# A change to a kernel

A Trainium2 kernel in raw Bass. Each change is traced through the code before it is run; then its result is given, and at the end why.

## The inputs

From the reference program:

~~~python
D_MODEL = 1024
BATCH = 1
SEQ = 256
DEPTH = 2
CTX_LEN = 256
GRID_W = 64
HEAD_DIM = 64
N_Q_HEADS = 8
N_KV_HEADS = 2
GQA_GROUP = N_Q_HEADS // N_KV_HEADS
Q_WIDTH = N_Q_HEADS * HEAD_DIM
KV_WIDTH = N_KV_HEADS * HEAD_DIM
CONV_WIDTH = D_MODEL - Q_WIDTH
CONV_KERNEL = 31
IN_COLS = Q_WIDTH + 2 * KV_WIDTH + 2 * CONV_WIDTH
Q_BLOCK = 128
ROPE_THETA = 10000.0
ATTN_SCALE = HEAD_DIM ** -0.5
PEER_HEADS = 8
PEER_KEYS = 128
PEER_N = PEER_KEYS * PEER_KEYS
PEER_QDIM = 128
PEER_HALF = PEER_QDIM // 2
PEER_TOPK = 16
PEER_CHUNK = 128
EPS = 1e-6
DEPTH_2 = 1
D_MIX = D_MODEL
D_ATTN = D_MIX // 2
N_Q_HEADS_2 = D_ATTN // HEAD_DIM
Q_PER_KV = N_Q_HEADS_2 // N_KV_HEADS
WINDOW = 128
BLOCK = WINDOW
D_SSM = D_MIX - D_ATTN
SSM_GROUP = 16
N_SSM_GROUPS = D_SSM // SSM_GROUP
STATE = 64
D_KV = N_KV_HEADS * HEAD_DIM
D_IN = D_ATTN + 2 * D_KV + D_SSM
D_FF = ((8 * D_MODEL // 3 + 127) // 128) * 128
N_MOD = 9
_drawn_inputs = setup_inputs
def setup_inputs(seed=0):
    out = dict(first_inputs(seed))
    for name, value in second_inputs(seed + 1).items():
        if name != "x":
            out[name + "_2"] = value
    return out
def setup_inputs(seed=0):
    import zlib
    import numpy as np
    out = dict(_drawn_inputs(seed))
    spreads = {}
    factors = {'q_gain': 8.0,
     'k_gain': 8.0,
     'conv_b': 3.409,
     'ln_g': 4.512,
     'ln_b': 4.835,
     'beta_attn': 4.75,
     'beta_conv': 4.914,
     'final_g': 2.85,
     'g_pre_ff1_2': 5.216,
     'g_post_ff1_2': 7.48,
     'g_pre_mix_2': 3.383,
     'g_post_mix_2': 12.21,
     'attn_sinks_2': 16.012,
     'ssm_a_re_2': 64.0,
     'ssm_a_im_2': 36.12,
     'ssm_log_step_2': 44.72,
     'ssm_b_re_2': 51.664,
     'ssm_b_im_2': 58.36,
     'ssm_c_re_2': 57.12,
     'ssm_c_im_2': 53.408,
     'ssm_b_glu_2': 39.808,
     'g_attn_out_2': 23.726,
     'g_ssm_out_2': 26.055,
     'g_pre_ff2_2': 5.677,
     'g_post_ff2_2': 26.998}
    for name, (base, spread) in spreads.items():
        noise = np.random.default_rng([zlib.crc32(name.encode()), seed]).standard_normal(out[name].shape)
        drawn = base * np.exp(spread * noise) if base else spread * noise
        out[name] = __import__('jax').numpy.asarray(drawn.astype(out[name].dtype))
    for name, factor in factors.items():
        out[name] = (out[name] * factor).astype(out[name].dtype)
    return out
~~~

## The kernel

This version passes the check below. Parts that the changes do not touch are left out, as marked.

~~~python
from contextlib import ExitStack
import numpy as np
import concourse.bass as bass
from concourse import mybir
F32 = mybir.dt.float32
F32R = mybir.dt.float32r
U32 = mybir.dt.uint32
ALU = mybir.AluOpType
ACT = mybir.ActivationFunctionType
AX = mybir.AxisListType
M_, AD, SU = ALU.mult, ALU.add, ALU.subtract
RING = 4
# ... lines 13 to 49 left out
FILLS = ((6, 10, 14, 3), (14, 25, 24, 4))
AHEAD_STEPS = {"pe": (4, 4), "act": (0, 3)}
# ... lines 52 to 54 left out
def _u_turns(l):
    fill_a, fill_b, fill_c, fill_w = FILLS[l]
    search, rest = 4 * fill_a + 2 * fill_b, 3 * fill_c
    tiles, step = [], 0
# ... lines 59 to 74 left out
def _plain_tiles():
    fill_a, fill_b, fill_c, fill_w = FILLS[1]
    search, made, begin = 4 * fill_a + 2 * fill_b, set(), 0
# ... lines 78 to 96 left out
    def after(self, *labels):
        self.n += self.by
        self.note(*labels)
        return self.sem
# ... lines 101 to 107 left out
        self.values, self.bank, self.slot, self.freed, self.buffer, self.low = {}, {}, {}, {}, {}, {}
# ... lines 109 to 111 left out
        self.engine, self.met = engine, {}
# ... lines 113 to 125 left out
        self.area, self.at = area, base
# ... lines 127 to 139 left out
class Attention:
# ... lines 141 to 152 left out
    def keys(self, n):
        g, _, _, qt = self.todo[n]
        return self.groups[g][1][qt]
    def width(self, n):
        return 128 * len(self.keys(n))
# ... lines 158 to 163 left out
class Memory:
# ... lines 165 to 270 left out
        b.at = Attention(("first", l), b.q, b.kk, b.vtok, groups, Lay(self.area, lay.at))
# ... lines 272 to 277 left out
    def peer(self, l):
# ... lines 279 to 312 left out
        b.keys = lay.take(1024).rearrange("p (h k) -> p h k", h=8)
        b.hx = lay.take(1024)
        b.qT = lay.take(8 * b.T).rearrange("p (t k q) -> p t k q", k=8, q=128)
# ... lines 316 to 319 left out
        if l == 0:
            self.u_rows[0] += [b.qT[:, t].rearrange("p k q -> p (k q)") for t in range(2)]
# ... lines 322 to 324 left out
        at = lay.at - 8 * D
# ... lines 326 to 391 left out
def sync_program(e, M):
# ... lines 393 to 405 left out
    def columns(name, weights, c0, cols=256):
# ... lines 407 to 427 left out
    def peer(l):
# ... lines 429 to 432 left out
        load(("keys", l), A["keysT"][l], 1024)
# ... lines 434 to 469 left out
def tensor_program(e, M):
# ... lines 471 to 476 left out
    def bank(label, reader, among=None):
        if among is None:
            while turn[0] % 8 in kept:
                turn[0] += 1
            b = turn[0] % 8
            turn[0] += 1
        else:
            n = own.get(among, 0)
            own[among] = n + 1
            b = among[n % len(among)]
        if evacuated[b] is not None:
            w.wait_ge(*evacuated[b])
        evacuated[b] = reader
        book.bank[label] = b
        return M.PS[b]
# ... lines 492 to 553 left out
        made = []
# ... lines 555 to 566 left out
        made = chunks(order, width)
# ... lines 568 to 590 left out
    def attend(a, side=lambda: None):
        outs = {}
        def scores(n):
            g, i, kv, qt = a.todo[n]
            base, N, k0, q0 = 64 * kv, a.width(n), 128 * a.keys(n)[0], a.groups[g][0] + 128 * qt
# ... lines 596 to 605 left out
        def values(n):
# ... lines 607 to 616 left out
            else:
                for qt, keys in enumerate(tiles):
                    ins = products(o[base:base + 64, 128 * qt:128 * qt + 128],
                                   [(a.vtok[:, kc, base:base + 64], PT[:, j, 128 * qt:128 * qt + 128])
                                    for j, kc in enumerate(keys)])
# ... lines 622 to 710 left out
        out_unit(0, 2)
        out_unit(0, 3)
        squares(("mg", l, 1), 4, Tq, lambda k: M.ACC[:, k, 0:Tq])
        out_unit(1, 0)
        roots(("mg", l, 1), b.roots[2], Tq, ("row", l, 1), act)
        for u in range(1, 4):
            out_unit(1, u)
    def peer(l):
        b = M.peers[l]
        T, HR, D = b.T, b.HR, b.D
        mods(1)
        squares(("peer", l), 8, T, lambda k: M.ACC[:, k, 0:T])
        mods(1)
        roots(("peer", l), b.rstd, T, ("g", ("peer", l), 7))
        mods(1, flush=l == 1)
        ready = ("low", "h", ("peer", l), 7)
        project(("pq", l), W4, 1024, T, HR, lambda k: ("low", "h", ("peer", l), k), lambda m: (act, ("pj", ("pq", l), m)),
                n_first=2)
        for i in range(2):
            w.wait_ge(dve, ("h", ("peer", l), 4 * i + 3))
            o = bank(("hx", l, i), (act, ("hx", l, i)))
            transposes(o, [M.ACC[:, 4 * i + k, 0:128] for k in range(4)]).then_inc(pe.after(("hx", l, i)), 1)
        def u_plain(a, steps):
            w.wait_ge(act, ("hX", l))
            w.wait_ge(*M.here(("U", l, a // 2)))
            o = bank(("pu", l, a), (act, ("gelu", l, a)))
            kept.add(book.bank[("pu", l, a)])
            v = M.u_tile(l, a).rearrange("p (k m) -> p k m", k=8)
            for n in range(steps):
                if n == 1 and not plain(l, a - 1):
                    u_sum(a - 1)
                for k in range(8 * n // steps, 8 * (n + 1) // steps):
                    ins = e.matmul(o[:, 0:D], v[:, k, :], b.hX[:, k, :], start=(k == 0), stop=(k == 7))
                if n == steps - 1:
                    ins.then_inc(pe.after(("pu", l, a), ("pa", l, a)), 1)
                    book.freed.setdefault(("U", l, a // 2), {})["pe"] = ("pu", l, a)
                yield
            kept.discard(book.bank[("pu", l, a)])
        def u_product(a, steps):
            name = ("u", l, a)
            w.wait_ge(dve, ready)
            w.wait_ge(*M.low(name))
            o = bank(("pu", l, a), (act, ("gelu", l, a)))
            kept.add(book.bank[("pu", l, a)])
            v = M.tile(name)
            if l == 0:
                pairs = M.three(lambda s, k: v[s][:, k, :], lambda s, k: HR[:, s, k, b.first:T], range(8))
            else:
                pairs = [(v[s][:, k, :], HR[:, :, k, b.first:T] if s == 0 else HR[:, 0, k, b.first:T])
                         for k in range(8) for s in range(2)]
            last = len(pairs) - 1
            for n in range(steps):
                if l == 1 and n == 1 and a >= 1 and not plain(l, a - 1):
                    u_sum(a - 1)
                for m in range(len(pairs) * n // steps, len(pairs) * (n + 1) // steps):
                    width = D if l == 0 or m % 2 == 1 else 2 * D
                    ins = e.matmul(o[:, 0:width], pairs[m][0], pairs[m][1], start=(m == 0), stop=(l == 0 and m == last),
                                   skip_group_check=l == 1)
                if n == steps - 1:
                    ins.then_inc(pe.after(("pu", l, a), ("used", name)), 1)
                yield
            if l == 0:
                kept.discard(book.bank[("pu", l, a)])
        def u_sum(a):
            w.wait_ge(act, ("part", l, a))
            e.matmul(M.PS[book.bank[("pu", l, a)]][:, 0:D], b.ident_r, b.part_r[a % 2], start=False, stop=True,
                     skip_group_check=True).then_inc(pe.after(("pa", l, a)), 1)
            kept.discard(book.bank[("pu", l, a)])
        def early():
            for a in range(128):
                yield from u_plain(a, 4) if plain(l, a) else u_product(a, 4)
                yield
            if l == 1:
                u_sum(127)
        fill_a, fill_b, fill_c, fill_w = FILLS[l]
        filling = early()
        def fill(n):
            for _ in range(n):
                next(filling, None)
        w.wait_ge(act, ("pj", ("pq", l), 7))
        w.wait_ge(act, ("keys", l))
        quad = early_steps = 0
        for t in range(T // 128):
# ... lines 794 to 800 stand in the diff
                fill(fill_a - (early_steps if h4 == 0 else 0))
            fill(2 * fill_b)
            fill(2 * fill_c)
            if 128 * (t + 1) <= b.first:
                continue
            early_steps = AHEAD_STEPS["pe"][l]
            fill(early_steps)
            w.wait_ge(dve, ("ww", l, t))
            o = bank(("ti", l, t), (act, ("it", l, t)))
            transposes(o, (b.I1, b.I2, b.WW)).then_inc(pe.after(("ti", l, t)), 1)
            fill(fill_c)
            for _ in range(min(128, 128 * (t + 1) - b.first) // 4):
                half = quad % 2
                w.wait_ge(dve, ("oh", l, quad))
                w.wait_ge(act, ("oh", l, quad))
                o = bank(("ow", l, quad), (act, ("stage", l, quad)))
                for j in range(4):
                    ins = e.matmul(o[:, 128 * j:128 * j + 128], b.OH[:, half, 0, j, :], b.OH[:, half, 1, j, :],
                                   start=True, stop=True)
                ins.then_inc(pe.after(("ow", l, quad)), 1)
                quad += 1
                fill(fill_w)
        for _ in filling:
            pass
        pe.note(("chosen", l))
        if l == 0:
            for tb in range(D // 128):
                for half in range(2):
                    bank(("y", l, tb, half), (act if half == 0 else dve, ("yout", l, tb, half)), (2 * tb + half,))
            for a in range(128):
                name, x = ("v", l, a), M.AG[(a + 2) % 4]
                v = M.SR[book.buffer.get(name, 0)]
                w.wait_ge(*M.low(name))
                w.wait_ge(dve, ("alow", l, a))
                for tb in range(D // 128):
                    for r, c in ((0, 0), (0, 1), (1, 0)):
                        for half in range(2):
                            ins = e.matmul(M.PS[2 * tb + half][:, :], x[:, r, 128 * tb:128 * tb + 128],
                                           v[:, c, 512 * half:512 * half + 512], start=(a == 0 and (r, c) == (0, 0)),
                                           stop=(a == 127 and (r, c) == (1, 0)), skip_group_check=True)
                    if a == 127:
                        ins.then_inc(pe.after(("y", l, tb), ("used", name), ("vused", l, a)), 1)
                if a < 127:
                    ins.then_inc(pe.after(("used", name), ("vused", l, a)), 1)
            for m in range(8):
                o = bank(("yt", l, m), (dve, ("xp", l, m)), (m,))
                for tb in range(D // 128):
                    w.wait_ge(act if m < 4 else dve, ("yout", l, tb, m // 4))
                w.wait_ge(dve, ("vrow", l, 127))
                transposes(o, [y[:, 128 * m:128 * m + 128] for y in [b.sum] + b.Y]).then_inc(
                    pe.after(("yt", l, m)), 1)
        else:
            for m in range(8):
                bank(("yt", l, m), (dve, ("xp", l, m)), (m,))
            for a in range(128):
                name, x = ("v", l, a), M.AG[(a + 2) % 4]
                v = M.SR[book.buffer.get(name, 0)]
                w.wait_ge(*M.low(name))
                w.wait_ge(dve, ("alow", l, a))
                if a == 127:
                    w.wait_ge(dve, ("vrow", l, b.first - 1))
                for m in range(8):
                    e.matmul(M.PS[m][:, b.first:T + D], v[:, 0, 128 * m:128 * m + 128], x[:, :, 0:D], start=(a == 0),
                             stop=False, skip_group_check=True)
                    ins = e.matmul(M.PS[m][:, b.first:T], v[:, 1, 128 * m:128 * m + 128], x[:, 0, 0:D], start=False,
                                   stop=False, skip_group_check=True)
                    if a == 127:
                        n = b.first
                        for h in range(128 // n):
                            ins = e.matmul(M.PS[m][:, 0:n], b.sum[:, 128 * m:128 * m + 128],
                                           M.c("ident")[:, n * h:n * h + n], start=False, stop=False,
                                           skip_group_check=True)
                        ins.then_inc(pe.after(("yparts", l, m)), 1)
                if a < 127:
                    ins.then_inc(pe.after(("used", name), ("vused", l, a)), 1)
            pe.note(("used", ("v", l, 127)), ("vused", l, 127))
            for m in range(8):
                w.wait_ge(act, ("ylow", l, m))
                e.matmul(M.PS[m][:, b.first:T], b.ident_r, b.last_r[m], start=False, stop=True,
                         skip_group_check=True).then_inc(pe.after(("yt", l, m)), 1)
        pe.note(("end", "peer", l))
    def feed_forward(n):
        squares(("ff", n), 8, 256, lambda k: M.ACC[:, k, 0:256])
        roots(("ff", n), M.frstd, 256, ("g", ("ff", n), 7))
        made = [(wname, 2 * c + i) for wname, c, i in gate_up()]
# ... lines 886 to 1038 left out
def scalar_program(e, M):
# ... lines 1040 to 1042 left out
    tiles = [0]
# ... lines 1044 to 1070 left out
                e.copy(M.mrow[:, 256 * (k % 2):256 * (k % 2) + 256], ps(("row", k))[:, 0:256]).then_inc(
                    act.after(("mrow", k)), 1)
# ... lines 1073 to 1118 left out
        made = chunks(order, width)
# ... lines 1120 to 1266 left out
    def peer(l):
# ... lines 1268 to 1272 left out
        def take_q(m):
            w.wait_ge(pe, ("pj", ("pq", l), m))
            e.copy(b.qT[:, :, m, :], ps(("pj", ("pq", l), m))[:, 0:T].rearrange("p (t q) -> p t q", q=128)).then_inc(
# ... lines 1276 to 1284 left out
        w.wait_ge(*M.here(("keys", l)))
        e.copy(b.keys, M.slot(("keys", l), 1024).rearrange("p (h k) -> p h k", h=8)).then_inc(act.after(("keys", l)), 1)
        book.freed.setdefault(("keys", l), {})["act"] = ("keys", l)
# ... lines 1288 to 1325 left out
        def gelu(a):
            w.wait_ge(pe, ("pu", l, a) if l == 0 else ("pa", l, a))
            x = b.GS[a % b.ngs]
            if a >= 128 - KEPT[l]:
                x = b.kept[a + KEPT[l] - 128]
                w.wait_ge(pe, ("rt", l, T // 128 - 1, 3))
# ... lines 1332 to 1337 left out
        fill_a, fill_b, fill_c, fill_w = FILLS[l]
        filling = early()
        def fill(n):
            for _ in range(n):
                next(filling, None)
# ... lines 1343 to 1356 left out
        quad = early_steps = 0
        for t in range(T // 128):
            fill(4 * fill_a + 2 * fill_b - early_steps)
            w.wait_ge(dve, ("wsub", l, t))
            e.activation(b.WW, b.WW, ACT.Exp).then_inc(act.after(("wexp", l, t)), 1)
            fill(2 * fill_c)
            if 128 * (t + 1) <= b.first:
                continue
            early_steps = AHEAD_STEPS["act"][l]
            fill(early_steps)
# ... lines 1367 to 1373 left out
            fill(fill_c)
            one_hot(quad)
            blocks = (128 - lo) // 16
            for tb in range(blocks):
                n_st = t0 // 16 + tb
                sv = b.stage[n_st % 2].rearrange("p (a t) -> p a t", t=16)
                for qd in range(4):
# ... lines 1381 to 1390 left out
                    fill(fill_w)
# ... lines 1392 to 1423 left out
        made = [(wname, c, i) for wname, c, i in gate_up()]
# ... lines 1425 to 1545 left out
def vector_program(e, M):
# ... lines 1547 to 1633 left out
        made = chunks(order, width)
# ... lines 1635 to 1750 left out
            w.wait_ge(act, ("high", "y", l, 4 * h + k))
            stt(HR[:, 1, 4 * h + k, 0:Tq], b.half(h, k), b.beta(h, k), HR[:, 0, 4 * h + k, 0:Tq].bitcast(F32), M_, SU,
                ("low", "y", l, 4 * h + k))
        def take_out(h, u):
            w.wait_ge(act, ("row", l, h))
            made = (2 * u, 2 * u + 1)
            for m in made:
                w.wait_ge(pe, ("po", l, h, m))
                if (h, m) >= (0, 2):
                    w.wait_ge(dve, ("xq", l, *((h, m - 2) if m >= 2 else (0, 6 + m))))
                for s, (a, z) in b.streams:
                    stt(b.part[m % 2][:, a:z], ps(("po", l, h, m))[:, a:z], M.MOD[l][:, 16 + m, s:s + 1],
                        b.rows[h][:, a:z], M_, M_, ("po", l, h, m))
            for m in made:
                w.wait_ge(dve, ("po", l, h, m))
                tt(M.XT[:, m, 0:Tq], M.XT[:, m, 0:Tq], b.part[m % 2], AD, ("xq", l, h, m), ("xo", l, m))
        attend(b.at, side)
        for _ in tap:
            pass
        mods(1)
        mu = b.tmps[0][:, 0:Tq]
        w.wait_ge(pe, ("mu", l))
        ts(mu, ps(("mu", l))[:, 0:Tq], 1.0 / 512, None, M_, None, ("mu", l))
        last()
        for k in range(4):
            tt(b.y[:, k, 0:Tq], b.y[:, k, 0:Tq], mu, SU, ("mean", l, k))
        for k in range(3):
            part_low(0, k)
        out_low(0, 0)
        part_low(0, 3)
        out_low(0, 1)
        inverse(("mg", l, 0), b.roots[1], Tq)
        out_low(0, 2)
        inverse(("ln", l), b.roots[0], Tq)
        take_out(0, 0)
        r = roots(("ln", l))
        for k in range(4):
            stt(b.y[:, k, 0:Tq], b.y[:, k, 0:Tq], M.v(f"ln_g{l}", k), r[:, 0:Tq], M_, M_, ("lng", l, k))
        out_low(0, 3)
        take_out(0, 1)
        for k in range(4):
            part_low(1, k)
        take_out(0, 2)
        out_low(1, 0)
        inverse(("mg", l, 1), b.roots[2], Tq)
        take_out(0, 3)
        out_low(1, 1)
        for u in range(4):
            if u + 2 < 4:
                out_low(1, u + 2)
            take_out(1, u)
    def best16(sets, step):
        found, replaced, second = [], [], []
        for S, W, top, at in sets:
            e.max(top[:, 0:8], S).then_inc(dve.after(), 1)
            found.append(dve.n)
        step(0)
        for (S, W, top, at), n in zip(sets, found):
            w.wait_ge(dve, n)
            e.match_replace(W, top[:, 0:8], S, -3.0e38).then_inc(dve.after(), 1)
            replaced.append(dve.n)
        step(1)
        for S, W, top, at in sets:
            e.max_index(at[:, 0:8], top[:, 0:8], S).then_inc(dve.after(), 1)
        step(2)
        for (S, W, top, at), n in zip(sets, replaced):
            w.wait_ge(dve, n)
            e.max(top[:, 8:16], W).then_inc(dve.after(), 1)
            second.append(dve.n)
        step(3)
        for (S, W, top, at), n in zip(sets, second):
            w.wait_ge(dve, n)
            e.max_index(at[:, 8:16], top[:, 8:16], W).then_inc(dve.after(), 1)
    def choose(l, t, fill, fill_a, fill_b, fill_c):
        b = M.peers[l]
        tsv = b.TS.rearrange("p (h c) r -> p h c r", c=2)
        tiv = b.TIf.rearrange("p (h c) r -> p h c r", c=2)
        for h4 in range(4):
            o = ps(("rt", l, t, h4))
            w.wait_ge(pe, ("rt", l, t, h4))
# ... lines 1831 to 1837 stand in the diff
            fill(spread(fill_a, 5)[4], False)
        last()
        e.tensor_copy(b.TIf, b.TI).then_inc(dve.after(), 1)
        bs = b.BS.rearrange("p (h r) -> p h r", r=16)
        bj = b.BJ.bitcast(U32).rearrange("p (h r) -> p h r", r=16)
        cv = b.cand.rearrange("p (h x) -> p h x", h=8)
        for r, (i0, ni, nj) in enumerate(PAIRS):
            tt(cv[:, :, 16 * r:16 * r + ni * nj].rearrange("p h (a b) -> p h a b", a=ni),
               tsv[:, :, 0, i0:i0 + ni].unsqueeze(3).to_broadcast([128, 8, ni, nj]),
               tsv[:, :, 1, 0:nj].unsqueeze(2).to_broadcast([128, 8, ni, nj]), AD)
        last()
        for h0 in (0, 4):
            best16([(cv[:, h0 + j, 0:WIDTH], b.SW[j][:, 0:WIDTH], bs[:, h0 + j, :], bj[:, h0 + j, :]) for j in range(4)],
                   lambda i: fill(spread(fill_b, 5)[i], False))
            fill(spread(fill_b, 5)[4], False)
            last()
        place, row, low4 = b.BJ.bitcast(U32), b.R2.bitcast(U32), b.R2f.bitcast(U32)
        ts(b.R1.bitcast(U32), place, 1920, 19, ALU.bitwise_or, ALU.logical_shift_left)
        ts(row, place, 4, None, ALU.logical_shift_right, None)
        e.tensor_copy(b.mxs, bs[:, :, 0]).then_inc(dve.after(), 1)
        n = dve.n
        ti_steps = b.R1f.rearrange("p (h r) -> p h r", r=16)
        e.tensor_copy(ti_steps[:, :, 0], tiv[:, :, 0, 0]).then_inc(dve.after(), 1)
        tt(ti_steps[:, :, 1:16], tiv[:, :, 0, 1:16], tiv[:, :, 0, 0:15], SU)
        w.wait_ge(dve, n - 1)
        stt(low4, place, 15, row, ALU.bitwise_and, ALU.logical_shift_left)
        last()
        stt(place, low4, 15, row, ALU.bitwise_and, ALU.logical_shift_right)
        last()
        e.tensor_copy(b.R2f, place).then_inc(dve.after(), 1)
        ww = b.WW.rearrange("p (h r) -> p h r", r=16)
        w.wait_ge(dve, n)
        if 128 * t > b.first:
            w.wait_ge(pe, ("ti", l, t - 1))
        tt(ww, bs, b.mxs.unsqueeze(2).to_broadcast([128, 8, 16]), SU, ("wsub", l, t))
        i2_values = tiv[:, :, 1, :]
        for Rf, marks, op, values, I in ((b.R1, "steps", ALU.is_ge, ti_steps, b.I1),
                                         (b.R2f, "iota", ALU.is_equal, i2_values, b.I2)):
            part = spread(fill_c, 6)
            for h0 in (0, 4):
                ev = b.eq.rearrange("p (j r) -> p j r", r=16)
                last()
                tt(ev, Rf[:, 16 * h0:16 * h0 + 64].unsqueeze(2).to_broadcast([128, 64, 16]),
                   M.c(marks)[:, 0:16].unsqueeze(1).to_broadcast([128, 64, 16]), op)
                fill(part.pop())
                e4 = b.eq.rearrange("p (h k r) -> p h k r", h=4, k=16)
                last()
                tt(e4, e4, values[:, h0:h0 + 4, :].unsqueeze(2).to_broadcast([128, 4, 16, 16]), M_)
                fill(part.pop())
                last()
                e.tensor_reduce(I[:, 16 * h0:16 * h0 + 64], ev, AX.X, ALU.add).then_inc(dve.after(), 1)
                fill(part.pop())
        w.wait_ge(act, ("wexp", l, t))
        e.tensor_reduce(b.sm, ww, AX.X, ALU.add).then_inc(dve.after(), 1)
        last()
        e.reciprocal(b.sm, b.sm).then_inc(dve.after(), 1)
        last()
        of_sum = b.sm.unsqueeze(2).to_broadcast([128, 8, 16])
        if 128 * t < b.first:
            tt(b.w0.rearrange("p (h r) -> p h r", r=16), ww, of_sum, M_)
            stt(b.R1f, b.I1, 128.0, b.I2, M_, AD)
            last()
            e.tensor_copy(b.idx, b.R1f).then_inc(dve.after(("experts", l)), 1)
        if 128 * (t + 1) > b.first:
            tt(ww, ww, of_sum, M_, ("ww", l, t))
    def one_hot(l, quad):
        b = M.peers[l]
        half, tok = quad % 2, 4 * quad
        w.wait_ge(act, ("it", l, M.block_of(l, quad)))
        if quad >= 2:
            w.wait_ge(pe, ("ow", l, quad - 2))
        tt(b.OH[:, half, 0], M.c("iota").unsqueeze(1).to_broadcast([128, 4, 128]),
           b.iT[:, 1, tok:tok + 4].unsqueeze(2).to_broadcast([128, 4, 128]), ALU.is_equal)
        for j in sorted({0, 1, 2, 3} - set(ACT_TOKENS)):
            ts(b.OH[:, half, 1, j, :], M.c("iota"), b.iT[:, 0, tok + j:tok + j + 1], b.iT[:, 2, tok + j:tok + j + 1],
               ALU.is_equal, M_, ("oh", l, quad))
    def peer(l):
        b = M.peers[l]
        T, HR, D = b.T, b.HR, b.D
        if l == 0:
# ... lines 1918 to 1938 left out
        fill_a, fill_b, fill_c, fill_w = FILLS[l]
# ... lines 1940 to 1958 left out
        def fill(n, own=True):
            mine[0] = own
            for _ in range(n):
                next(filling, None)
        w.wait_ge(act, ("keys", l))
        for a in range(b.ahead):
            u_low(a)
        for t in range(T // 128):
            choose(l, t, fill, fill_a, fill_b, fill_c)
# ... lines 1968 to 1970 left out
            fill(fill_c)
            for quad in range(t0 // 4, (128 * (t + 1) - b.first) // 4):
                one_hot(l, quad)
                fill(fill_w)
# ... lines 1975 to 2130 left out
        made = [(wname, c, i) for wname, c, i in gate_up()]
# ... lines 2132 to 2301 left out
def gpsimd_program(e, M):
# ... lines 2303 to 2309 left out
    def peer(l):
# ... lines 2311 to 2324 left out
        fill_a, fill_b, fill_c, fill_w = FILLS[l]
# ... lines 2326 to 2353 left out
        def fill(n):
            for _ in range(n):
                next(filling, None)
        for t in range(T // 128):
            mine[0] = True
            fill(4 * fill_a + 2 * fill_b)
            mine[0] = False
            if (l, t) == (0, 1):
                w.wait_ge(dve, ("experts", l))
                w.wait_ge(dve, ("top", l, t, 3))
                for k in range(U_ROWS):
                    u_row(k)
            fill(2 * fill_c)
# ... lines 2367 to 2375 left out
            fill(fill_c)
# ... lines 2377 to 2381 left out
            for n in range(t0 // 16, (128 * (t + 1) - b.first) // 16):
                fill(4 * fill_w)
# ... lines 2384 to 2409 left out
        fill(5 + 5 * l)
# ... lines 2411 to 2416 left out
        fill(5)
        load_g(KEPT[l] // 2 + 1)
        fill(5)
        load_w(1)
        fill(3)
# ... lines 2422 to 2508 left out
    I = {k: np.asarray(v) for k, v in inputs.items()}
# ... lines 2510 to 2562 left out
~~~

## The check

Each version is built for the chip and then run in the instruction-level simulator with its race detector on. The run must end, and the outputs must be finite and agree with the reference within bounds. A version can fail by a data race, a semaphore race, a deadlock, NaN or inf, wrong values, a read of memory that it has not written, or a refusal by the build. The simulator fills memory that was never written with NaN and refuses most reads of bytes that still belong to an earlier tile. The race detector takes semaphore waits and drains, with what follows from them, as order. Queue order serves between TensorE's matmuls and transposes, except in the row-tile case below; on another engine it does not order a compute instruction's write after an earlier compute instruction's read, whatever the distance. It also counts as data races, when nothing orders them, two engines on one PSUM bank and 32-partition quadrant, reads included; two matmuls from different row tiles of one tiling mode into one bank and quadrant; and two Pool instructions in which different Q7 cores both read or both write the same 16 partitions, the cores being counted from each operand's start partition. A wait on an engine's compute instruction covers its earlier compute instructions. Most reads of SBUF or PSUM bytes last written under another tensor's name are refused, padding included.

## Change 1, to the kernel above

~~~diff
--- before.py
+++ after.py
@@ -794,7 +794,7 @@
             for h4 in range(4):
                 o = bank(("rt", l, t, h4), (dve, ("top", l, t, h4)))
                 for j in range(4):
-                    h, c = 4 * (h4 // 2) + j, h4 % 2
+                    h, c = 2 * h4 + j // 2, j % 2
                     ins = e.matmul(o[:, 128 * j:128 * j + 128], b.qT[64 * c:64 * c + 64, t, h, :],
                                    b.keys[64 * c:64 * c + 64, h, :], start=True, stop=True)
                 ins.then_inc(pe.after(("rt", l, t, h4)), 1)
@@ -1831,7 +1831,7 @@
             last()
             sets = []
             for j in range(4):
-                hc = 2 * (4 * (h4 // 2) + j) + h4 % 2
+                hc = 4 * h4 + j
                 sets.append((o[:, 128 * j:128 * j + 128], b.SW[j][:, 0:128], b.TS[:, hc, :], b.TI[:, hc, :]))
             best16(sets, lambda i: fill(spread(fill_a, 5)[i], False))
             dve.note(("top", l, t, h4))
~~~

### Trace

1. The diff has two hunks.
 - Hunk 1, `tensor_program`, `peer`: `h, c` becomes `2 * h4 + j // 2, j % 2`. It selects partitions and head slices of `b.qT` and `b.keys` for four matmuls into the one PSUM bank labelled `("rt", l, t, h4)`.
 - Hunk 2, `vector_program`, `choose`: `hc` becomes `4 * h4 + j`. It selects the destination row in `b.TS` and `b.TI` for each 128-column slice of that bank.
 - No semaphore, count, shape or allocation changes.

2. Do the two hunks agree on meaning? Old layout: h4=0 gives (h,c) = (0,0),(1,0),(2,0),(3,0), with hc = 0,2,4,6. h4=1 gives c=1 with hc = 1,3,5,7. h4=3 gives h 4..7, c=1, with hc = 9,11,13,15.
 New layout: h4=0 gives (0,0),(0,1),(1,0),(1,1), with hc = 0,1,2,3. h4=2 gives (4,0),(4,1),(5,0),(5,1), with hc = 8..11. h4=3 gives (6,0)..(7,1), with hc = 12..15.
 The consumer views use `rearrange("p (h c) r -> p h c r", c=2)`, so hc must be 2h+c. 2(2·h4 + j//2) + j%2 = 4·h4 + j, which matches. All 16 pairs are covered once. The values would be right.

3. Are the operands ready and in bounds? `w.wait_ge(act, ("pj", ("pq", l), 7))` covers all eight q copies, and `w.wait_ge(act, ("keys", l))` covers the whole of `b.keys`. h runs 0..7, inside `h=8` of keys and `k=8` of qT. The earlier use of head 1 with c=1 needs nothing further. Closed.

4. Does anything read `b.TS` or `b.TI` part-way through the h4 loop? The first printed reads are `e.tensor_copy(b.TIf, b.TI)` and the candidate adds; a `last()` stands in front of each of them. They follow all four h4 trips, so the changed filling order is invisible to them. Within `best16` the four sets still use distinct `b.SW[j]` and distinct hc. Closed.

5. Is the bank safe between TensorE and VectorE? `bank(("rt", l, t, h4), (dve, ("top", l, t, h4)))` records the reader, VectorE waits on `("rt", l, t, h4)`, and `dve.note(("top", l, t, h4))` comes after the last `max_index`. The increment hangs on `ins` of j=3. That handover is unchanged.

6. What does each group of four matmuls do in the array? Each operand spans partitions `64 * c:64 * c + 64`, so K = 64. The stationary operand is qT with 128 columns, so the output is 128 partitions: all four quadrants. The moving operand has 128 columns, and the output columns are `128 * j:128 * j + 128`.
 Old, h4=0: all four start at partition 0, the same row tile. Old, h4=1: all four start at partition 64, again one row tile, in another bank label.
 New, every h4: j=0 starts at partition 0, j=1 at 64, j=2 at 0, j=3 at 64. The tiling mode is the same (64 rows by 128 columns), but the row tiles alternate.

7. Do row tiles 0 and 64 now meet in one bank and quadrant? `o` is one `M.PS[b]`; 4 × 128 fp32 columns = 2 KiB, exactly one bank. j=0 writes bytes 0-511 on partitions 0-127 and j=1 writes bytes 512-1023 on the same partitions. Bank and all quadrants are shared, though the columns are disjoint.
 The Trainium skill's page on PSUM says that different row tiles may not access one bank at the same time, that the ISA does not prevent it, and that such writes raise a collision even at separate columns, with software left to synchronise them. The TensorE page has matmuls on different row groups start about 4 ns apart, so j=0 and j=1 would overlap.

8. Does something order them? The j loop contains only `ins = e.matmul(...)`; there is no `w.wait_ge`, and only the last matmul increments, after the loop. `fill(fill_a - ...)` comes after the group, so no other instruction sits between j=0 and j=1. In-order start and completion of matmuls is queue order, which the check does not accept across row tiles. The first pair, at l=0, t=0, h4=0, is already unordered. The same holds for j=1/j=2 and j=2/j=3, and for every h4, t and l.

9. Does `start=True` on each matmul damage another slice? It clears bits over the bank, not data, and no later matmul accumulates on these slices. Results of j=0 stay. This is no separate fault.

10. Weighing: index mapping, readiness, bounds and handover to VectorE all close. The alternating 64-row tiles into one `rt` bank do not close, and the pair exists on every schedule from the first score group. The values in the simulator would probably be correct, so the race detector is what should object: a PSUM bank conflict between TensorE matmuls of different row tiles.

Verdict before the run: it fails with a data race (chance of passing: 4 in 100).

### Result

The version failed with a data race.

~~~text
PsumBankConflict: PSUM bank conflict (core 0): PE WRITE(ps2) and the earlier PE WRITE(ps2) both use PSUM bank 2, partitions 0-31, and nothing orders them: the earlier instruction is PE instruction #1503 and engine PE is only synchronized with PE instructions through #1502. PSUM collision: two Tensor Engine matmuls from different row tiles (stationary operands at SBUF partitions 0 and 64, tiling mode 64x128) write the same PSUM bank quadrant (partitions 0-127 and 0-127) without ordering. The PE array runs different row tiles of one tiling mode concurrently; on trn2 this is NRT error 1004 (PSUM_COLLISION) at 4 or more fp32 columns per matmul and silently wrong sums at 1-2 columns.
Prior Instruction I-2790 :  PE Matmult wait:S[act_done]>=298 out=[dt.float32@ps2_set:[[512, 128], [1, 128]]] in=[dt.float32@area_set+9744:[[16300, 64], [1, 128]], dt.float32@area_set+11792:[[16300, 64], [1, 128]]] start_tensor_calc=True stop_tensor_calc=True tile_size=(64, 128) tile_position=(0, 0) 
Current Instruction I-2791 :  PE Matmult out=[dt.float32@ps2_set+128:[[512, 128], [1, 128]]] in=[dt.float32@area_set+1052944:[[16300, 64], [1, 128]], dt.float32@area_set+1054992:[[16300, 64], [1, 128]]] start_tensor_calc=True stop_tensor_calc=True tile_size=(64, 128) tile_position=(64, 0) 
~~~

## Trying a fix

Steps 6 to 8 found this fault. Instructions I-2790 and I-2791 are the l=0, t=0, h4=0 pair j=0 and j=1: tile positions (0, 0) and (64, 0), both into ps2, columns 0 and 128. PE is synchronized only through #1502, so #1503 remains open. A PE completion wait between the row tiles must order them.

~~~diff
--- before.py
+++ after.py
@@ -794,8 +794,12 @@
             for h4 in range(4):
                 o = bank(("rt", l, t, h4), (dve, ("top", l, t, h4)))
-                for j in range(4):
-                    h, c = 2 * h4 + j // 2, j % 2
-                    ins = e.matmul(o[:, 128 * j:128 * j + 128], b.qT[64 * c:64 * c + 64, t, h, :],
-                                   b.keys[64 * c:64 * c + 64, h, :], start=True, stop=True)
+                for c in range(2):
+                    if c == 1:
+                        ins.then_inc(pe.after(), 1)
+                        w.wait_ge(pe, pe.n)
+                    for j in (c, c + 2):
+                        h = 2 * h4 + j // 2
+                        ins = e.matmul(o[:, 128 * j:128 * j + 128], b.qT[64 * c:64 * c + 64, t, h, :],
+                                       b.keys[64 * c:64 * c + 64, h, :], start=True, stop=True)
                 ins.then_inc(pe.after(("rt", l, t, h4)), 1)
                 fill(fill_a - (early_steps if h4 == 0 else 0))
~~~

Slices 0 and 2 run on row tile 0, then a completion wait covers both before slices 1 and 3 run on row tile 64. Head grouping and `hc` stay, and the label still sits on the last matmul. The new risk is one unlabelled PE increment per group and a wait by PE on its own count; VectorE uses `dve.after()` and `w.wait_ge(dve, n)` alike. The left-out helper is likely generic, so passing is likely. Chance of passing: 90 in 100.

The patched version passed the check.

The run confirms that the wait gives the race detector the missing order and that the kept mapping gives values within bounds; the patched version was not run on a chip. The patch cures the fault: slices 1 and 3 start only after slices 0 and 2 complete. It gives up the overlap of the two row tiles inside a group. A separate bank for each `c` is another place to mend.

## Why change 1 failed

The rule is on the Trainium skill's PSUM page: matmuls from different row tiles of one tiling mode may not write one PSUM bank and quadrant at the same time, and software must order them. Before the change `c` was `h4 % 2`, constant over the group, so each group wrote its bank from one row tile.

A chip would be harmed: the page measured a collision error at 4 or more fp32 columns per matmul. That hardware run was not made for this kernel.

The trace in hindsight. The verdict before the run was right, and steps 6 to 8 decided it.

One step is false in a detail. Step 4 calls the `b.TIf` copy and the candidate adds the first printed reads of `b.TS` and `b.TI`. `best16` already reads `b.TS` inside the h4 loop, as `top[:, 0:8]` in `match_replace` and in `max_index`. Those reads take the rows that the same call has just written, after `w.wait_ge(dve, n)`, so the new filling order does not disturb them. For the later reads, step 4 rests on `last()`, whose body is left out.

The failing run stopped at the race and compared no values. The patched version keeps `h = 2 * h4 + j // 2` and `hc = 4 * h4 + j`, and its pass bears out the mapping of step 2 and the conclusion of step 4. The trace named no second fault, and the run of the patched version showed none.

To carry over. When a change reorders small matmuls that share a PSUM bank, list the start partition of each one's operands. If two of one tiling mode differ as row tiles within one bank and quadrant with nothing ordering them, disjoint columns do not help; each row tile needs its own bank or quadrants, or a wait or an explicit drain between them.
